# A change to a kernel

A Trainium2 kernel in raw Bass. Each change is traced through the code before it is run; then its result is given, and at the end why.

## The inputs

From the reference program:

~~~python
D_MODEL = 1024
BATCH = 1
SEQ = 512
DEPTH = 1
GDN_HEADS = 4
GDN_HEAD_DIM = 128
GDN_WIDTH = GDN_HEADS * GDN_HEAD_DIM
CONV_WIDTH = 4
CHUNK = 64
SWA_HEADS = 8
SWA_HEAD_DIM = 64
SWA_WIDTH = SWA_HEADS * SWA_HEAD_DIM
DILATED_CONFIGS = ((128, 1), (512, 4), (2048, 16))
BAND_BLOCK = 128
MIX_WIDTH = GDN_WIDTH + SWA_WIDTH
IN_SIZES = (3 * GDN_WIDTH, GDN_WIDTH, GDN_HEADS, GDN_HEADS, SWA_WIDTH, SWA_WIDTH, SWA_WIDTH)
IN_COLS = sum(IN_SIZES)
IN_SPLITS = tuple(int(c) for c in np.cumsum(IN_SIZES)[:-1])
D_FF = 2816
FFN_CONV_WIDTH = 3
RMS_EPS = 1e-6
L2_EPS = 1e-6
SSM_GROUP = 16
SSM_STATE = 64
SSM_WIDTH = D_MODEL // 2
SSM_GROUPS = SSM_WIDTH // SSM_GROUP
HEAD_DIM = 64
N_HEADS = D_MODEL // HEAD_DIM
N_KV = N_HEADS // 4
HPG = N_HEADS // N_KV
ATTN_WIDTH = N_HEADS * HEAD_DIM
KV_WIDTH = N_KV * HEAD_DIM
CMP_BLOCK = 32
CMP_STRIDE = 16
CMP_HIDDEN = 4 * HEAD_DIM
SLC_BLOCK = 64
SLC_TOPK = 16
WINDOW = 512
Q_CHUNK = 64
FORCED_SCORE = 1e4
N_GROUPS = 4
EPS = 1e-6
def setup_inputs(seed=0):
    out = dict(first_inputs(seed))
    for name, value in second_inputs(seed + 1).items():
        if name != "x":
            out[name + "_2"] = value
    return out
def setup_inputs(seed=0):
    import zlib
    import numpy as np
    out = dict(_drawn_inputs(seed))
    spreads = {}
    factors = {'ln1': 2.932,
     'gdn_norm': 5.278,
     'ln2': 3.687,
     'ada_b_2': 3.891,
     'norm1_g_2': 8.0,
     'ssm_lam_re_2': 8.0,
     'ssm_lam_im_2': 5.3,
     'ssm_log_dt_2': 5.835,
     'ssm_b_re_2': 7.019,
     'ssm_b_im_2': 7.405,
     'ssm_c_re_2': 8.0,
     'ssm_c_im_2': 7.351,
     'nsa_cmp_pos_2': 8.0,
     'norm2_g_2': 3.656,
     'moe_b_group_2': 8.0,
     'moe_b_expert_2': 8.0,
     'final_g_2': 2.786}
    for name, (base, spread) in spreads.items():
        noise = np.random.default_rng([zlib.crc32(name.encode()), seed]).standard_normal(out[name].shape)
        drawn = base * np.exp(spread * noise) if base else spread * noise
        out[name] = __import__('jax').numpy.asarray(drawn.astype(out[name].dtype))
    for name, factor in factors.items():
        out[name] = (out[name] * factor).astype(out[name].dtype)
    return out
~~~

## The kernel

This version passes the check below. Parts that the changes do not touch are left out, as marked.

~~~python
import itertools
import math
from contextlib import ExitStack
from dataclasses import dataclass
import numpy as np
import concourse.bass as bass
from concourse import mybir
F32 = mybir.dt.float32
ALU = mybir.AluOpType
ACT = mybir.ActivationFunctionType
AX = mybir.AxisListType.X
NEG = -1e30
# ... lines 13 to 15 left out
NEXP = 32
NDYN = 16
NPAIR = NEXP // 2
# ... lines 19 to 25 left out
    at, n = {}, 0
    for name, *shape in items:
        w = int(np.prod(shape))
        at[name] = (n, shape)
# ... lines 30 to 44 left out
    half = i % 64
# ... lines 46 to 73 left out
class Signals:
# ... lines 75 to 85 left out
    def at(self, name, *key):
        return self.sem(name), 1 if self.counted is None else self.counted[0][(name, *key)]
    def bank_now(self, *key):
        return self.ps[:, self.place[key], :]
# ... lines 90 to 95 left out
        sem, by = self.s.up(self.name, *key)
# ... lines 97 to 119 left out
class Memory:
    def __init__(self, nc, ctx):
# ... lines 122 to 169 left out
        self.upper(upper, "downs", [128, 4096], F32)
# ... lines 171 to 175 left out
    def at(self, o, *shape):
        n = math.prod(shape)
        if o < BASE:
            assert o + n <= BASE, (o, n)
            ap = self.A[:, o:o + n]
        else:
            ap = self.plain[:, o - self.plain_at:o - self.plain_at + n]
        if len(shape) == 2:
            ap = ap.rearrange("p (a b) -> p a b", a=shape[0])
        elif len(shape) == 3:
            ap = ap.rearrange("p (a b c) -> p a b c", a=shape[0], b=shape[1])
        return ap
# ... lines 188 to 351 left out
    def moe_views(self):
# ... lines 353 to 377 left out
        self.idx, self.idw, self.idh = (new(*n).bitcast(U32) for n in ((2, NBLK), (NDYN,), (2, NDYN)))
# ... lines 379 to 384 left out
        self.gud = new(4096)
        self.diag2 = self.gud[:, 0:1024]
        self.dnd = [new(2048) for _ in range(2)]
        self.sqj_late = [self.dnd[0][:, 512 * i:512 * i + 512] for i in range(2)]
# ... lines 389 to 394 left out
        self.xTd = self.cst[:, c + 1024:c + 2048].rearrange("p (k n) -> p k n", k=8)
# ... lines 396 to 437 left out
        turn, half = divmod(j, 2)
# ... lines 439 to 468 left out
class Plan:
    def __init__(self, m, I):
# ... lines 471 to 502 left out
        for i in range(NEXP):
            self.load(f"moe{i}", I["moe_gu"][i])
# ... lines 505 to 550 left out
    def halves(self, m, part, u):
        if isinstance(u, tuple):
            return m.hx["mid"][:, 0, u[2], :], m.hx["mid"][:, 1, u[2], :]
        return m.units[part][:, u % 4, 0, :], m.units[part][:, u % 4, 1, :]
# ... lines 555 to 592 left out
def act_program(nc, m, s, p, I):
    a, at, up = nc.scalar, s.at, s.up
# ... lines 595 to 606 left out
    def hi_of(c, k, kind, src):
# ... lines 608 to 610 left out
        copy(p.halves(m, c.part, u)[0], src).then_inc(*up("gemm_act", "hi", c.part, u))
# ... lines 612 to 640 left out
    def gemm(name, before=None, between=None, ks=None):
# ... lines 642 to 1043 left out
    for half in range(2):
# ... lines 1045 to 1050 left out
    def tokens(key, xT, i):
# ... lines 1052 to 1054 left out
        if key == "xTd" and i:
            a.wait_ge(*at("moe_pe", "gud", 2 * i - 1))
        for f in range(4, 8):
            ins = func(xT[:, f, :], s.bank("moe", key, i, 1)[:, H4[f - 4]], ACT.Identity,
                       bias=m.mod[:, 24 + f:25 + f], scale=m.sc2[:, f:f + 1])
        ins.then_inc(*up("moe_act", key, i))
    def more_hidden(d):
        a.wait_ge(*at("moe_pe", "aTd", d))
        if d:
            a.wait_ge(*at("moe_pe", "dnd", d - 1, 1))
        copy(fl2(m.aTd), s.bank("moe", "aTd", d)[:, 0:256]).then_inc(*up("moe_act", "aTd", d))
    tokens("xT", m.xT[0], 0)
    tokens("xTd", m.xTd, 0)
    for i in range(NPAIR):
# ... lines 1069 to 1072 left out
        func(m.sgb[i % 2], s.bank("moe", "gu", i)[:, 0:256], ACT.Silu).then_inc(*up("moe_act", "silu", i))
        if i % 2:
            a.wait_ge(*at("moe_pe", "gud", i))
            if d:
                a.wait_ge(*at("moe_pe", "aTd", d - 1))
            func(m.sgbd, s.bank("moe", "gud", d)[:, 0:256], ACT.Silu).then_inc(*up("moe_act", "silud", d))
        elif i:
            more_hidden(d - 1)
        if i + 1 < NPAIR:
            tokens("xT", m.xT[(i + 1) % 2], i + 1)
            if i % 2:
                tokens("xTd", m.xTd, d + 1)
    more_hidden(NPAIR // 2 - 1)
    for b, n in enumerate(LATE):
        for half in range(2):
# ... lines 1088 to 1102 left out
def dve_program(nc, m, s, p):
    v, at, up = nc.vector, s.at, s.up
# ... lines 1105 to 1142 left out
    def lo_of(c, k, kind, src):
        u = p.unit[c.name, k, kind]
        v.wait_ge(*at("gemm_act", "hi", c.part, u))
        hi, lo = p.halves(m, c.part, u)
        tt(lo, src, hi.bitcast(F32), SUB).then_inc(*up("gemm_dve", "lo", c.part, u))
    def gemm(name, before=None, between=None, ks=None):
# ... lines 1149 to 1533 left out
        for half, q in enumerate(two):
# ... lines 1535 to 1537 left out
        for half, q in enumerate(two):
# ... lines 1539 to 1726 left out
    for half in range(2):
# ... lines 1728 to 1772 left out
    def tokens(key, xT, i):
# ... lines 1774 to 1776 left out
        if key == "xTd" and i:
            v.wait_ge(*at("moe_pe", "gud", 2 * i - 1))
        for f in range(4):
            ins = ts(xT[:, f, :], s.bank("moe", key, i, 0)[:, H4[f]], m.sc2[:, f:f + 1], m.mod[:, 24 + f:25 + f], MUL, ADD)
        ins.then_inc(*up("moe_dve", key, i))
    def rows_out(key, i, n):
        for half in range(2):
# ... lines 1784 to 1787 left out
            tt(m.yo[n % 4][:, q], s.bank("moe", key, i, half), m.grow[:, q], MUL).then_inc(*up("moe_dve", "yo", n, half))
    ch = Chain(v, s, "fin_dve")
    R = lambda i: m.rt[:, i, :]
    def rows_late(key, i, b):
        n = LATE[b]
        v.wait_ge(*at("dma_wrow"))
        for half in range(2):
# ... lines 1795 to 1798 left out
            stt(m.yo[n % 4][:, q], s.bank("moe", key, i, half), m.wrow[:, b:b + 1], m.grow[:, q],
                MUL, MUL).then_inc(*up("moe_dve", "yo", n, half))
        for half in range(2):
# ... lines 1802 to 1818 left out
    tokens("xTd", m.xTd, 0)
    v.wait_ge(*at("row_act", "g2", 1))
    for i in range(NPAIR):
# ... lines 1822 to 1825 left out
        tt(m.sgb[i % 2], m.sgb[i % 2], s.bank("moe", "gu", i)[:, 256:512], MUL).then_inc(*up("moe_dve", "up", i))
        if last:
            sum_of(1)
        if i % 2:
            v.wait_ge(*at("moe_act", "silud", d))
            tt(m.sgbd, m.sgbd, s.bank("moe", "gud", d)[:, 256:512], MUL).then_inc(*up("moe_dve", "upd", d))
# ... lines 1832 to 1834 left out
        v.tensor_copy(fl2(m.aT[i % 2]), s.bank("moe", "aT", i)[:, 0:256]).then_inc(*up("moe_dve", "aT", i))
        if not last:
            tokens("xT", m.xT[(i + 1) % 2], i + 1)
            if i % 2:
                tokens("xTd", m.xTd, d + 1)
            rows_out("dn", i, out_of(i))
        if i % 2 == 0 and i:
            rows_out("dnd", d - 1, more_of(d - 1))
# ... lines 1843 to 1846 left out
    rows_late("dnd", NPAIR // 2 - 1, 1)
    sum_of(3)
    for n, (t, half) in enumerate(TILES):
# ... lines 1850 to 1860 left out
def dve_route(v, m, s):
    at, up, K = s.at, s.up, m.K
# ... lines 1863 to 1927 left out
    ch(ts(m.idh[:, 0, :], ej, 2.0, None, MUL))
    ch(ts(m.idh[:, 1, :], ej, 2.0, 1.0, MUL, ADD), "idh")
# ... lines 1930 to 1938 left out
def pool_program(nc, m, s, p, I):
    g, at, up = nc.gpsimd, s.at, s.up
# ... lines 1941 to 1951 left out
        U = m.units[c.part]
        for k in range(1, c.kn, 2):
            u = p.unit[name, k, "w"]
            g.wait_ge(*at("gemm_act", "hi", c.part, u))
            tt(U[:, u % 4, 1, :], c.w[:, k, :], U[:, u % 4, 0, :].bitcast(F32),
               SUB).then_inc(*up("gemm_pool", "lo", c.part, u))
    def attention(kind, turns, P, st, gate, before={}):
        for j in range(turns.nu):
            if j in before:
                before[j]()
            g.wait_ge(*at(kind + "_dve", "rd", j | 1))
            for e, piece in turns.of(j):
                q = slice(piece.col, piece.col + piece.n)
                share = gate(piece, j)
                ts(P[j % 8][:, q], P[j % 8][:, q], st[:, 2, e:e + 1], share, MUL,
                   MUL if share is not None else ALU.bypass).then_inc(*up(kind + "_pool", "scaled", j))
    def nsa_gate(piece, j):
        head = 8 * (piece.pair // 4) + 4 * (j % 2) + piece.pair % 4
        return m.gv[:, piece.tile, 1 + piece.br, head:head + 1]
    fence(0)
    attention("swa", SWA, m.swa_P, m.swa_st, lambda piece, j: None)
    fence(1)
    fac = lambda i, t: bc(m.g[:, i, 4 * t:4 * t + 4].unsqueeze(2), 4, 128)
    g.wait_ge(*at("gdn_dve", "facs"))
    for t in range(4):
        if t >= 2:
            g.wait_ge(*at("gdn_pe", "op", t - 2, 3))
        tt(m.gtmp[(4 * t + 3) % 8], hv(m.qt[:, t, :]), fac(11, t), MUL).then_inc(*up("gdn_pool", "op", t, 3))
    for lv in range(5):
        for t in range(4):
            if lv:
                g.wait_ge(*at("gdn_pe", "Y", lv - 1, t))
            else:
                g.wait_ge(*at("gdn_dve", "AT", t))
            tt(hv(m.mt[:, t, :]), hv(m.AT[:, t, :]), bc(K["mb"][:, lv, :].unsqueeze(1), 4, 64),
               MUL).then_inc(*up("gdn_pool", "mt", lv, t))
        for t in range(4):
            if lv == 0:
                tt(hv(m.Ke[:, t, :]), hv(m.kt[:, t, :]), fac(9, t), MUL).then_inc(*up("gdn_pool", "Ke", t))
            if lv == 1:
                tt(hv(m.Kd[:, t, :]), hv(m.kt[:, t, :]), fac(10, t), MUL).then_inc(*up("gdn_pool", "Kd", t))
    for t in range(3):
        g.wait_ge(*at("gdn_act", "osq", t, 3))
        tt(m.O[:, t, :], m.O[:, t, :], m.z[:, t, :], MUL).then_inc(*up("gdn_pool", "oz", t))
    for name in GU:
        gemm(name)
    def ssm_zeros():
        g.wait_ge(*at("cmp_pe", "h", 1, 1))
        fill(g.memset(m.T, 0.0), "T")
        fill(g.memset(m.Hb[:, :, 0:1], 0.0), "Hb")
    g.wait_ge(*at("gemm_act", "rows", "wng"))
    attention("nsa", NSA, m.nsa_P, m.nsa_st, nsa_gate, {4: ssm_zeros})
    fence(16)
    for c in range(2):
        for i in range(4):
            g.wait_ge(*at("gemm_dve", "ms", c, i))
            dst = m.mT[:, 4 * c + i, :]
            tt(dst, dst, m.tm1[i], ADD).then_inc(*up("gemm_pool", "mT", c, i))
    g.wait_ge(*at("gemm_pe", "step", "w_out21", 7 - LASTK))
    g.tensor_copy(m.triR, K["triS"])
    g.tensor_copy(m.onesR, m.ones)
    ts(m.ones64R, m.ones, 1.0 / 64, None, MUL).then_inc(*up("moe_pool", "consts"))
    for ap in (*m.gx, m.gxd):
        ins = g.memset(ap, 0.0)
    ins.then_inc(*up("moe_pool", "zeros"))
    g.wait_ge(*at("moe_pool", "zeros"))
    g.wait_ge(*at("dma_xs"))
    g.wait_ge(*at("route", "idx"))
    gu_halves = I["moe_gu"].rearrange("e p (h n) -> (e p h) n", h=2)
    dn_rows = I["moe_dn"].rearrange("e p n -> (e p) n")
    off = lambda ap: bass.IndirectOffsetOnAxis(ap=ap, axis=0)
    def gather(dst, block, sem, key):
        g.indirect_dma_start(out=dst, out_offset=None, in_=m.xs_d, in_offset=off(m.idx[:, 1, block:block + 1]),
                             bounds_check=511, oob_is_err=False).then_inc(*up(sem, key, by=16))
    def weights(dst, rows, idx, h, last, sem, key):
        g.indirect_dma_start(out=dst, out_offset=None, in_=rows, in_offset=off(idx[:, h:h + 1]), bounds_check=last,
                             oob_is_err=False).then_inc(*up(sem, key, by=16))
    def scatter(block, n):
        g.wait_ge(*at("moe_dve", "yo", n, 1))
        g.indirect_dma_start(out=m.y_d, out_offset=off(m.idx[:, 0, block:block + 1]), in_=m.yo[n % 4], in_offset=None,
# ... lines 2032 to 2038 stand in the diff
            weights(m.dnd[half], dn_rows, m.idw, 2 * d + half, NEXP * 128 - 1, f"dyn_dn{half}", d)
    g.memset(m.wrow, 0.0).then_inc(*up("moe_pool", "wrow"))
    g.wait_ge(*at("dma_y0"))
    gather(m.gx[0], 0, "gx0", 0)
    gather(m.gxd, NPAIR, "gxd", 0)
    g.wait_ge(*at("route", "idh"))
# ... lines 2045 to 2051 stand in the diff
    gather(m.gxd, NPAIR + 1, "gxd", 1)
    for i in range(NPAIR):
# ... lines 2054 to 2060 stand in the diff
        if i % 2 and d + 2 < NPAIR // 2:
            g.wait_ge(*at("moe_pe", "xTd", d + 1, 1))
            gather(m.gxd, NPAIR + d + 2, "gxd", d + 2)
        if i == 2:
            g.wait_ge(*at("moe_pool", "wrow"))
            g.wait_ge(*at("dma_w"))
            for b, block in enumerate((NPAIR - 1, NBLK - 1)):
                g.indirect_dma_start(out=m.wrow[:, b:b + 1], out_offset=None, in_=m.w_d, in_offset=off(m.idx[:, 0, block:block + 1]),
                                     bounds_check=1023, oob_is_err=False).then_inc(*up("dma_wrow", by=16))
        if i < NPAIR - 1:
            scatter(i, out_of(i))
        if i % 2 == 0 and i:
            if i == NPAIR - 2:
                scatter(NPAIR + d - 1, more_of(d - 1))
            g.wait_ge(*at("moe_pe", "dnd", d - 1, 1))
            downs(d)
            if i < NPAIR - 2:
                scatter(NPAIR + d - 1, more_of(d - 1))
LATE = (NBLK - 2, NBLK - 1)
TILES = [(0, 0), (1, 0), (0, 1), (1, 1), (2, 0), (2, 1), (3, 0), (3, 1)]
def y_in(m, p, t):
    return m.ring[p.ring[f"moe{2 * NPAIR - 4 + t // 2}"][0]][:, 2048 * (t % 2):2048 * (t % 2) + 2048]
SIDES = ((4, 5, 6, 7), (0, 1, 2, 3))
LAST, LASTK = ("w_out1", "down12", "w_out21"), 3
CMP_ROUNDS = 20
CMP_HIDDEN, CMP_ROWS, CMP_O = (0, 2, 4, 5), 0, 6
CMP_GELU, SSM_SIN = (4, 5), 4
CMP_KEYS, CMP_VALUES = 7, 9
CMP_S, CMP_SCORES, CMP_EXP = (7, 8, 13, 14), (8, 9, 14, 15), (9, 10, 15, 16)
CMP_SHARES, CMP_PT, CMP_COPY = (10, 11, 16, 17), (11, 12, 17, 18), (12, 13, 18, 19)
SSM_ROT, SSM_TABLES = (1, 1, 2, 3), 10
ITEMS = {8: {2: (0,), 3: (1,), 4: (2,), 5: (3,)}, 6: {1: (0,), 2: (1,), 3: (2,), 4: (3,)}, 4: {1: (0,), 2: (1,), 3: (2, 3)}}
WIN = [f"w_in{c}" for c in range(7)]
GU = [f"gu{c}" for c in range(11)]
DOWN = [f"down{n}{i}" for n in range(2) for i in range(3)]
W2 = [f"w2_{c}" for c in range(6)]
MERGE = ["glu", "w2_6", "w2_8", "nsa_wo0", "ssm_wo0", "w2_7", "w2_9", "nsa_wo1", "ssm_wo1"]
def pe_program(nc, m, s, p):
    pe, at, up = nc.tensor, s.at, s.up
    K, C, ident, ones = m.K, m.C, m.ident, m.ones
    banks = Banks(pe, s, m.PS)
    take, drop = banks.take, banks.drop
    def tp(o, i, rows=128):
        return pe.transpose(o, i, ident[0:rows, 0:rows])
    def group(o, pairs):
        n = len(pairs)
        for k, (l, r) in enumerate(pairs):
            ins = pe.matmul(o, l, r, start=(k == 0), stop=(k == n - 1))
        return ins
    fill_at = itertools.count()
    def fill(n, among=tuple(range(8))):
        b = take(("fill", next(fill_at)), among=among)
        for _ in range(n):
            pe.matmul(b[:, 0:256], ones, m.cst[:, 0:256], start=True, stop=True)
    def fence(i, filled=0):
        pe.drain().then_inc(*up("fence_pe", i))
        if filled:
            fill(filled)
        pe.wait_ge(*at("fence_act", i))
        pe.wait_ge(*at("fence_dve", i))
        pe.wait_ge(*at("fence_pool", i))
    def hx_tile(n, src, f, copied, among=tuple(range(8))):
        if f == 0:
            pe.wait_ge(*at("norm_dve", "scaled", n, 0, 1))
            pe.wait_ge(*at("norm_act", "scaled", n, 0, 3))
        if f == 4:
            pe.wait_ge(*at("norm_dve", "scaled", n, 1, 3))
        b = take(("hx", n, f), ("norm_dve", "copied" if copied else "lo", n, f), among=among)
        for t in range(4):
            ins = tp(b[:, H4[t]], src[:, t, H128(f)])
        ins.then_inc(*up("norm_pe", "xt", n, f))
    def first_gemm(name, n, src, copied, part="mid"):
        hx_tile(n, src, 0, copied)
        hx_tile(n, src, 1, copied)
        def ahead(k):
            if k + 2 < 8:
                hx_tile(n, src, k + 2, copied, tuple(b for b in range(8) if b not in banks.held))
        gemm(name, (n, part), ahead)
    def wait_hx(n, k):
        pe.wait_ge(*at("norm_dve", "lo", n, k))
    def gemm(name, hx=None, ahead=None, after=None, ks=None, among=tuple(range(8))):
# ... lines 2142 to 2146 left out
        bs = [s.bank_now(c.acc, i) for i in range(4)]
        def operands(k):
            wu = p.unit[name, k, "w"]
            wh, wl = p.halves(m, c.part, wu)
# ... lines 2151 to 2154 left out
            else:
                au = p.unit[name, k, "a"]
                pe.wait_ge(*at("gemm_dve", "lo", c.part, au))
                ah, al = p.halves(m, c.part, au)
# ... lines 2159 to 2209 left out
    def attention(kind, turns, operands, P, T, Q, ON_PT, O, last=None):
        nu = turns.nu
        for i in range(nu + TAIL):
# ... lines 2213 to 2232 left out
            if 0 <= j < nu and j % 2:
# ... lines 2234 to 2237 left out
                for piece in turns.pieces[j // 2]:
                    t, h = piece.tile, piece.pair
                    ob, values = s.bank_now(kind, "o", h), operands(piece)[2]
# ... lines 2241 to 2247 left out
                if last:
                    for h in turns.closes[j // 2]:
                        ins = last(h, s.bank_now(kind, "o", h))
# ... lines 2251 to 2353 left out
        for half in range(2):
# ... lines 2355 to 2467 left out
    for half in range(2):
# ... lines 2469 to 2550 left out
        for half, rows in enumerate(H64):
# ... lines 2552 to 2573 left out
        ins.then_inc(*up("rx_pe", "xt", h, t))
    def router(h, t, engine):
        if h == 0 and t == 0:
            take(("logits",), ("rx_dve", "logits"), hold=True, among=free[3:4])
        b = s.bank_now("logits")
        pe.wait_ge(*at(engine, "xt", h, t))
        for f in range(4):
            ins = pe.matmul(b[:, 36 * t:36 * t + 36], m.x4T[h][t][:, H4[f]], C["wr"][:, 4 * h + f, :],
                            start=h == t == f == 0, stop=h == 1 and t == f == 3)
        return ins
    def ahead(k):
        if k >= 6:
            router(0, k - 6, "rx_act")
        if k >= 4:
            router_T(0, k - 4, "rx_act")
    engine = ("rx_act", "rx_dve", "rx_act", "rx_dve")
    def after(i):
        if i == 0:
            router(0, 2, "rx_act")
        else:
            router_T(1, i - 1, engine[i - 1])
            if i == 1:
                router(0, 3, "rx_act")
            else:
                router(1, i - 2, engine[i - 2])
    gemm("w_out21", None, ahead, after)
    router_T(1, 3, engine[3])
    for t in range(2, 4):
        ins = router(1, t, engine[t])
    ins.then_inc(*up("rx_pe", "logits"))
    drop(("logits",))
    row_of("g2", m.diag2)
    fill(12)
    b = take(("route", "pos"), ("route", "cnt"))
    pe.wait_ge(*at("route", "mks"))
    pe.wait_ge(*at("moe_pool", "consts"))
    pe.matmul(b[:, 0:128], m.triR, fl2(m.mks), start=True, stop=False)
    for t in range(3):
        pe.matmul(b[:, 32 * t + 32:128].rearrange("p (t n) -> p t n", t=3 - t), m.onesR, bc(m.mks[:, t, :].unsqueeze(1), 3 - t, 32),
                  start=False, stop=False)
    for t in range(4):
        ins = pe.matmul(b[:, 128:160], m.ones64R, m.mks[:, t, :], start=False, stop=t == 3)
    ins.then_inc(*up("route_pe", "pos"))
    fill(11)
    b = take(("route", "tok"), ("route", "idx"))
    for n in range(8):
        if n % 4 == 0:
            pe.wait_ge(*at("route", "ohi", n // 4))
        ins = pe.matmul(b[:, 0:2 * NBLK], m.ohi[:, n // 4, n % 4, :], m.ohb[:, n, :], start=n == 0, stop=n == 7)
    ins.then_inc(*up("route_pe", "tok"))
    def tokens(key, gx, sem, i):
        pe.wait_ge(*at(sem, i))
        for q in range(2):
            b = take(("moe", key, i, q), (("moe_dve", "moe_act")[q], key, i))
            for f in range(4 * q, 4 * q + 4):
                ins = tp(b[:, H4[f % 4]], gx[:, H128(f)])
            ins.then_inc(*up("moe_pe", key, i, q))
    def gate_up(b, xT, w, ks, last):
        for k in ks:
            for half, rows in enumerate(H64):
                ins = pe.matmul(b[rows, :], xT[:, k, rows], w[half][:, k % w[half].shape[1], :], start=k == 0, stop=k == last)
        return ins
    def hidden(key, src, i):
        b = take(("moe", key, i), (("moe_act" if key == "aTd" else "moe_dve"), key, i))
        pe.wait_ge(*at("moe_dve", "upd" if key == "aTd" else "up", i))
        for f in range(2):
            ins = tp(b[:, H4[f]], src[:, H4[f]])
        ins.then_inc(*up("moe_pe", key, i))
    def down(key, aT, w, i, n_out):
        wd = [ap.rearrange("p (k n) -> p k n", k=2) for ap in w]
        for n in range(2):
            b = take(("moe", key, i, n), ("moe_dve", "yo", n_out, n))
            for k in range(2):
                for half, rows in enumerate(H64):
                    ins = pe.matmul(b[rows, :], aT[:, k, rows], wd[half][:, k, n * 512:(n + 1) * 512], start=k == 0,
                                    stop=k == 1)
            ins.then_inc(*up("moe_pe", key, i, n))
    def more_down(d):
        pe.wait_ge(*at("moe_act", "aTd", d))
        for half in range(2):
# ... lines 2654 to 2659 stand in the diff
        d = i // 2
        b = take(("moe", "gu", i), ("moe_dve", "up", i))
        pe.wait_ge(*at("moe_dve", "xT", i))
        pe.wait_ge(*at("moe_act", "xT", i))
        slots = [p.ring[f"moe{2 * i + half}"][0] for half in range(2)]
        for half in range(2):
            pe.wait_ge(*at(f"ring{slots[half]}", f"moe{2 * i + half}"))
        ws = [w8(m.ring[n]) for n in slots]
        if i == 0:
            gate_up(b, m.xT[0], ws, range(4), 7)
            tokens("xTd", m.gxd, "gxd", 0)
        gate_up(b, m.xT[i % 2], ws, range(4 if i == 0 else 0, 8), 7).then_inc(*up("moe_pe", "gu", i))
        if i % 2 == 0:
            take(("moe", "gud", d), ("moe_dve", "upd", d), hold=True)
            pe.wait_ge(*at("moe_dve", "xTd", d))
# ... lines 2675 to 2681 stand in the diff
        hidden("aT", m.sgb[i % 2], i)
        if i == NPAIR - 1:
            hidden("aTd", m.sgbd, d)
        if i % 2 == 0 and i:
            hidden("aTd", m.sgbd, d - 1)
        if i + 1 < NPAIR:
            tokens("xT", m.gx[(i + 1) % 2], f"gx{(i + 1) % 2}", i + 1)
            if i % 2:
                tokens("xTd", m.gxd, "gxd", d + 1)
        pe.wait_ge(*at("moe_dve", "aT", i))
        for e in (2 * i, 2 * i + 1):
            pe.wait_ge(*at(f"dn{e % 4}", e))
        down("dn", m.aT[i % 2], [m.dnr[(2 * i + half) % 4] for half in range(2)], i, out_of(i))
        if i % 2 == 0 and i:
            more_down(d - 1)
    more_down(NPAIR // 2 - 1)
    def late(b, n):
        t, half = TILES[n]
        q = slice(512 * half, 512 * half + 512)
        pe.wait_ge(*at("late_dve", "at", b))
        pe.wait_ge(*at("fin_act", "hi", b, half))
        pe.matmul(out[n], m.at_tok[:, b, t, :], m.rows[:, b, 0, q], start=b == 0, stop=False)
        pe.wait_ge(*at("late_dve", "lo", b, half))
        return pe.matmul(out[n], m.at_tok[:, b, t, :], m.rows[:, b, 1, q], start=False, stop=b == 1)
    out = {}
    for n in range(6):
        out[n] = take(("fin", n), ("fin_dve", "x", *TILES[n]))
        late(0, n)
    for n in range(8):
        if n >= 6:
            out[n] = take(("fin", n), ("fin_dve", "x", *TILES[n]))
            late(0, n)
        late(1, n).then_inc(*up("fin_pe", n))
def out_of(i):
    return i + max(0, i - 1) // 2
def more_of(d):
    return min(3 * d + 3, NBLK - 1)
FRONT_PACE = (0, 3, 2)
SSM_PACE = (SSM_FROM, 12, 7)
CMP_PACE = (0, 1, 1)
def run(main, *sides):
    turn, live = 0, [(main, 0, 1, 1), *((part, *pace) for part, pace in sides)]
    while live:
        for thread in tuple(live):
            part, begins, num, den = thread
            n = turn - begins
            for _ in range((n + 1) * num // den - n * num // den if n >= 0 else 0):
                if next(part, part) is part:
                    live.remove(thread)
                    break
        turn += 1
def sp_program(nc, m, s, p, I, out):
    sp, at, up = nc.sync, s.at, s.up
    before = {}
    def fence(i):
        sp.wait_ge(*at("fence_pe", i))
        sp.wait_ge(*at("fence_act", i))
        sp.wait_ge(*at("fence_dve", i))
        sp.wait_ge(*at("fence_pool", i))
    def read(name):
        if name.startswith("ada"):
            sp.wait_ge(*at("gemm_dve", "ada", int(name[3:]), 3))
        elif name.startswith("cmp"):
            sp.wait_ge(*at("cmp_pe", "h", int(name[3:]), 1))
        elif name.startswith("moe"):
            sp.wait_ge(*at("moe_pe", "gu", int(name[3:]) // 2))
        else:
            c = p.chunks["ssm_wo1" if name == "ssm_wo" else name]
            for k in c.ks[-2:]:
                u = p.unit[c.name, k, "w"]
                sp.wait_ge(*at("gemm_pool" if c.lo[k % 2] == "G" else "gemm_dve", "lo", c.part, u))
    def load(name):
        slot, src = p.ring[name]
        if slot in before:
            read(before[slot])
        before[slot] = name
        sp.dma_start(m.ring[slot][:, 0:src.shape[-1]], src).then_inc(*up(f"ring{slot}", name, by=16))
    def down(e):
        if e >= 4:
            sp.wait_ge(*at("moe_pe", "dn", e // 2 - 2, 1))
        sp.dma_start(m.dnr[e % 4], I["moe_dn"][e]).then_inc(*up(f"dn{e % 4}", e, by=16))
    def place_T(f):
        sp.wait_ge(*at("ssm_act", "G", f))
        if f == 0:
            sp.wait_ge(*at("fill_pool", "Hb"))
        else:
            sp.wait_ge(*at("ssm_pe", "y", f - 1))
        for j in range(8):
            sp.dma_start(m.T[16 * j:16 * j + 16, :, 16 * j:128],
                         m.G[0:16, :, 0:128 - 16 * j]).then_inc(*up("dma_T", f, by=16))
    x_v = I["x"].rearrange("(t p) d -> p t d", p=128)
    for t in range(4):
        sp.dma_start(m.x0[:, t, :], x_v[:, t, :]).then_inc(*up(f"x_in{t}", by=16))
    for name in p.ring:
        if name == "gu0":
            sp.wait_ge(*at("gdn_dve", "on", 3))
        if name == "glu":
            for f in range(4):
                place_T(f)
            fence(16)
            before.clear()
        load(name)
        if name == "w_in0":
            sp.wait_ge(*at("ring0", "w_in0"))
        if name.startswith("moe"):
            e = int(name[3:])
            if e == 0:
                sp.wait_ge(*at("gemm_dve", "lo", "late", p.unit["nsa_wo1", 7, "a"]))
                down(0)
                down(1)
            if e == 3:
                sp.wait_ge(*at("moe_pool", "zeros"))
                for n in range(8):
                    sp.dma_start(m.y_d[128 * n:128 * n + 128, :], m.gx[0]).then_inc(*up("dma_y0", by=16))
                sp.wait_ge(*at("norm_act", "scaled", "n2", 3))
                sp.dma_start(m.xs_d.rearrange("(t p) d -> p t d", p=128), m.xs5).then_inc(*up("dma_xs", by=16))
# ... lines 2798 to 2814 left out
def lay_out(w):
# ... lines 2816 to 2848 left out
    def halves(re, im):
        return np.concatenate([np.moveaxis(re, 1, 0), np.moveaxis(im, 1, 0)], 0)
    state = lambda v: halves(v, v)
    br, bi = f("ssm_b_re_2")[0], f("ssm_b_im_2")[0]
    cr, ci = f("ssm_c_re_2")[0].transpose(0, 2, 1), f("ssm_c_im_2")[0].transpose(0, 2, 1)
    ssm = np.stack([halves(br, bi), halves(bi, br), halves(cr, ci), halves(ci, cr)], 1)
# ... lines 2855 to 2890 left out
def kernel(**inputs):
# ... lines 2892 to 2894 left out
    def build(counted):
        nc = _bacc.Bacc("TRN2", target_bir_lowering=False, num_devices=1)
        I = {n[3:]: nc.dram_tensor(n, a.shape, F32, kind="ExternalInput").ap() for n, a in arrays.items()}
# ... lines 2898 to 2903 left out
~~~

## The check

Each version is built for the chip and then run in the instruction-level simulator with its race detector on. The run must end, and the outputs must be finite and agree with the reference within bounds. A version can fail by a data race, a semaphore race, a deadlock, NaN or inf, wrong values, a read of memory that it has not written, or a refusal by the build. The simulator fills memory that was never written with NaN and refuses most reads of bytes that still belong to an earlier tile.

## Change 1, to the kernel above

~~~diff
--- before.py
+++ after.py
@@ -2032,7 +2032,7 @@
                              bounds_check=1023, oob_is_err=False).then_inc(*up(f"yo{n % 4}", n, by=16))
     def halves(i):
         for half in range(2):
-            weights(m.gud[:, 2048 * half:2048 * half + 2048], gu_halves, m.idh[:, i % 2, :], i // 2 * 2 + half,
+            weights(m.dnd[half] if i == 1 else m.gud[:, 2048 * half:2048 * half + 2048], gu_halves, m.idh[:, i % 2, :], i // 2 * 2 + half,
                     2 * NEXP * 128 - 1, f"dyn_gu{half}", i)
     def downs(d):
         for half in range(2):
@@ -2045,7 +2045,7 @@
     g.wait_ge(*at("row_pe", "g2", 1))
     halves(0)
     gather(m.gx[1], 1, "gx1", 1)
-    downs(0)
+    halves(1)
     g.wait_ge(*at("moe_pe", "xT", 0, 1))
     gather(m.gx[0], 2, "gx0", 2)
     g.wait_ge(*at("moe_pe", "xTd", 0, 1))
@@ -2054,7 +2054,10 @@
         d = i // 2
         if i + 1 < NPAIR:
             g.wait_ge(*at("moe_pe", "gud", i))
-            halves(i + 1)
+            if i == 1:
+                downs(0)
+            else:
+                halves(max(i + 1, 2))
         if i + 3 < NPAIR:
             g.wait_ge(*at("moe_pe", "xT", i + 1, 1))
             gather(m.gx[(i + 1) % 2], i + 3, f"gx{(i + 1) % 2}", i + 3)
@@ -2654,6 +2657,7 @@
             pe.wait_ge(*at(f"dyn_dn{half}", d))
         down("dnd", m.aTd, m.dnd, d, more_of(d))
     wd_ = m.gud.rearrange("p (a k n) -> p a k n", a=2, k=4)
+    first_ = [m.dnd[half].rearrange("p (k n) -> p k n", k=4) for half in range(2)]
     fill(9)
     tokens("xT", m.gx[0], "gx0", 0)
     for i in range(NPAIR):
@@ -2675,7 +2679,7 @@
             pe.wait_ge(*at("moe_act", "xTd", d))
         for half in range(2):
             pe.wait_ge(*at(f"dyn_gu{half}", i))
-        gate_up(s.bank_now("moe", "gud", d), m.xTd, [wd_[:, half] for half in range(2)],
+        gate_up(s.bank_now("moe", "gud", d), m.xTd, first_ if i == 1 else [wd_[:, half] for half in range(2)],
                 range(4 * (i % 2), 4 * (i % 2) + 4), 7).then_inc(*up("moe_pe", "gud", i))
         if i % 2:
             drop(("moe", "gud", d))
~~~

### Trace

1. The hunks, in order.
- `halves(i)`: for `i == 1` the two gathers write `m.dnd[0]` and `m.dnd[1]` instead of the halves of `m.gud`. The semaphore stays `dyn_gu{half}`.
- Pool prologue: `downs(0)` gives way to `halves(1)`.
- Pool loop: trip 0 issues `halves(2)`, trip 1 `downs(0)`, trip 2 `halves(3)`.
- PE: new views `first_` over `m.dnd`.
- PE: trip 1's `gate_up` reads `first_`.

2. Shapes. `self.dnd = [new(2048) for _ in range(2)]` gives two buffers of 2048 columns. `gu_halves` has rows `(e p h)` of half a 4096-wide line, so 2048 columns fit each buffer exactly. `first_[half]` is `p (k n)` with k=4, n=512. Trip 1 uses ks 4..7, and `k % w[half].shape[1]` gives 0..3. Output width 512 fp32 is one PSUM bank. Nothing moves out of bounds.

3. Indices. `halves(1)` takes `m.idh[:, 1, :]`, columns 0 and 1. `halves(2)` takes plane 0, columns 2 and 3. The odd plane is `2*ej + 1`, the second half row, as for ks 4..7. The wait on `route idh` precedes all of these. Same values as before.

4. Is every half issued once? Prologue: 0, 1. Loop trip 0: `max(1, 2)` = 2. Trip 1: `downs(0)`. Trip 2: 3. Trip 7: 8. Trip 14: 15. Trip 15 issues none. All sixteen keys occur in ascending order, so per `dyn_gu{half}` the targets are 16, 32, 48, up to 256.

5. Is `m.gud` overwritten early? `halves(2)` follows `g.wait_ge(*at("moe_pe", "gud", 0))`, incremented by the last trip-0 matmul on it. Trip 1 does not read `m.gud`. `halves(3)` waits for `gud` 2. The first write still follows `row_pe g2`, which covers `diag2`. This closes.

6. Is `m.dnd` overwritten early? `downs(0)` in trip 1 follows the wait on `gud` 1, after the PE matmuls that read `first_`. `downs(1)` in trip 2 waits for `dnd` 0,1. PE reads the down weights first in `more_down(0)`, in its trip 2, after `dyn_dn{half}` for 0. The earlier first write of `m.dnd` stood at the same prologue position, so the alias `sqj_late` sees no earlier writer.

7. Can the engines lock? Pool trip 1 needs `gud` 1, which needs `dyn_gu` 1 (already issued) and tokens `xTd` 0. PE `more_down(0)` in trip 2 needs `downs(0)`, issued after `gud` 1, before any Pool wait on trip-2 work. No cycle shows.

8. The semaphore counts. Before the change, `halves(i + 1)` came only after `gud` i, and PE produces that after `pe.wait_ge(*at(f"dyn_gu{half}", i))`. So only one gather at a time was outstanding on each `dyn_gu{half}`. Now the Pool issues `halves(0)`, `gather(m.gx[1], 1, "gx1", 1)`, `halves(1)`. No wait stands between these. Can both `halves` be in flight on `dyn_gu0`? Yes: key 0 and key 1 each add 16, and PE's trip 0 waits for 16.

9. Does the common Pool queue order them? The Trainium skill's DMA page says that a DMA's 16 increments come from engines finishing independently, and that two DMAs in flight on one semaphore can meet the first target with increments of the second. For example, 15 engines of key 0 plus one early engine of key 1 make 16 while a share of key 0 is missing. Different destination buffers do not separate the counts, and issue order does not put all of key 0's increments before key 1's first.

10. The same repeats. `halves(2)` is issued after `gud` 0, which proves only the count of 16. Key 1 may still be outstanding, since PE waits for 32 in trip 1. Keys 1 and 2 thus share a semaphore too. From `halves(3)` on, `gud` 2 implies a count of 48, the total of every issued increment, so the overlap ends.

11. Do other streams overlap like this? `gx0` and `gx1` are separate semaphores, `gxd` transfers are separated by `xTd` waits, and `dma_y0` and `dma_wrow` appear with one keyless wait for the group. The new pattern is an intermediate target with a later DMA already counting.

12. Weighing. Buffers, shapes, indices and progress close. The waits for 16 and 32 on `dyn_gu0` and `dyn_gu1` can be met by different increments, with nothing ordering the second DMA's increments after the first wait. A stale read of `m.gud` would follow from that, but the ambiguous wait comes first. The forecast is a semaphore race at the trip-0 `dyn_gu` wait; the remaining doubt is whether the detector treats gathers of one Pool queue as ordered.

Verdict before the run: it fails with a semaphore race (chance of passing: 14 in 100).

### Result

The version failed with a semaphore race.

~~~text
SemaphoreRace: PE (I-15557) waits for semaphore $188 dyn_gu0 >= 16, which can be met by Pool (I-6864) (incremented it to 16) and also by Pool (I-6873) (incremented it to 32): on hardware the wait may pass after either.
~~~

## Trying a fix

Steps 8 and 9 found it: PE's I-15557 is trip 0's wait for 16 on `dyn_gu0`; Pool's I-6864 and I-6873 are the half-0 gathers of `halves(0)` and `halves(1)`. Half 1 and step 10's overlap share it. Gather 1 needs another idle count; `dyn_dn{half}`, its buffer's own, serves.

~~~diff
--- before.py
+++ after.py
@@ -2034,5 +2034,5 @@
         for half in range(2):
             weights(m.dnd[half] if i == 1 else m.gud[:, 2048 * half:2048 * half + 2048], gu_halves, m.idh[:, i % 2, :], i // 2 * 2 + half,
-                    2 * NEXP * 128 - 1, f"dyn_gu{half}", i)
+                    2 * NEXP * 128 - 1, f"dyn_dn{half}" if i == 1 else f"dyn_gu{half}", -1 if i == 1 else i)
     def downs(d):
         for half in range(2):
@@ -2679,5 +2679,5 @@
             pe.wait_ge(*at("moe_act", "xTd", d))
         for half in range(2):
-            pe.wait_ge(*at(f"dyn_gu{half}", i))
+            pe.wait_ge(*(at(f"dyn_dn{half}", -1) if i == 1 else at(f"dyn_gu{half}", i)))
         gate_up(s.bank_now("moe", "gud", d), m.xTd, first_ if i == 1 else [wd_[:, half] for half in range(2)],
                 range(4 * (i % 2), 4 * (i % 2) + 4), 7).then_inc(*up("moe_pe", "gud", i))
~~~

On `dyn_dn{half}`, key -1 makes 16, and `downs(0)` makes 32 only after `gud` 1, hence after PE's wait for 16. On `dyn_gu{half}`, key 2 follows `gud` 0 and key 3 follows `gud` 2, so one gather is outstanding at a time. No semaphore is added. The risks are key -1 in the left-out counting code and a hidden hazard on `m.dnd`; both look small. Chance of passing: 88 in 100.

The patched version passed the check.

The run confirms that the version with both hunks passes this check, though the patched version was not run on a chip. The patch cures the fault: key 1 no longer adds to `dyn_gu{half}`, and on either semaphore the next gather is issued after PE's wait for the previous one. No new wait stands in the Pool stream, so the early `halves(1)` and the moved `downs(0)` both stay. The printed code shows no other place to mend.

## Why change 1 failed

In the passing kernel `halves(i + 1)` stood behind `g.wait_ge(*at("moe_pe", "gud", i))`, and PE gave `gud` i only after its own wait on key i. That order protected the count.

The Trainium skill's DMA page gives the hazard: early completions of a later DMA can fill the count for which a wait meant an earlier one. The rule that keeps such a wait safe is that an increment that it does not count must be ordered after that wait, or after the increments that it counts. On a chip PE could read `m.gud` before all of it had landed (not run).

The trace in hindsight. The trace reached the real cause, and steps 8 and 9 decided it. The result settles the doubt in step 12, whether gathers from one Pool queue count as ordered: the checker does not take them so for this wait. Step 10's second overlap, keys 1 and 2 around the wait for 32, is not named by the message, but it follows from the same lines, and the patched version lacks it because key 1 has left `dyn_gu{half}`. Step 5's remark that `row_pe g2` covers `diag2` rests on the body of `row_of`, which is left out, but the failure does not turn on it.

To carry over. When a prefetch moves a DMA ahead of the wait that used to precede it, check its semaphore as well as its buffer: a separate destination does not help if an earlier DMA counts on the same semaphore and the moved DMA's increments are ordered neither after the wait for that earlier DMA nor after its increments.
